# A change to a kernel

A Trainium2 kernel in Tile. Each change is traced through the code before it is run; then its result is given, and at the end why.

## The inputs

From the reference program:

~~~python
D_MODEL = 1024
BATCH = 1
SEQ = 1024
DEPTH = 1
DEC_BATCH = 8
DEC_SEQ = 4
PAST_LEN = 512
PAGE_SIZE = 128
MIX_WIDTH = D_MODEL
ATTN_WIDTH = MIX_WIDTH // 2
SSM_WIDTH = MIX_WIDTH - ATTN_WIDTH
HEAD_DIM = 64
N_HEADS = ATTN_WIDTH // HEAD_DIM
SSM_GROUP = 16
N_GROUPS = SSM_WIDTH // SSM_GROUP
STATE_DIM = 64
D_FF = 4 * D_MODEL
PLE_DIM = 256
Q_BLOCK = 128
IN_WIDTH = 3 * ATTN_WIDTH + N_HEADS + SSM_WIDTH
ALPHA = (2.0 * DEPTH) ** 0.25
BETA = (8.0 * DEPTH) ** -0.25
LN_EPS = 1e-5
FGATE_BIAS = 3.0
DT_MIN = 1e-3
DT_MAX = 1e-1
NEG_INF = -1e30
kernel_name = "fox_s5_parallel_heads_deepnorm_step"
~~~

The reference program's inputs, by name, type and shape:

~~~text
x_prompt: float32 [1, 1024, 1024]
x_sample: float32 [8, 4, 1024]
cache_k: float32 [1, 40, 128, 8, 64]
cache_v: float32 [1, 40, 128, 8, 64]
cache_logf: float32 [1, 40, 128, 8]
state_re: float32 [1, 8, 32, 64]
state_im: float32 [1, 8, 32, 64]
page_table: int32 [8, 4]
p_prompt: float32 [1, 1, 1024, 256]
p_sample: float32 [1, 8, 4, 256]
ln_in_g: float32 [1024]
ln_in_b: float32 [1024]
w_in: float32 [1, 1024, 2056]
b_f: float32 [1, 8]
lam_re: float32 [1, 32, 64]
lam_im: float32 [1, 32, 64]
log_dt: float32 [1, 32]
b_re: float32 [1, 32, 64, 16]
b_im: float32 [1, 32, 64, 16]
c_re: float32 [1, 32, 16, 64]
c_im: float32 [1, 32, 16, 64]
d_skip: float32 [1, 32, 16]
w_glu: float32 [1, 512, 512]
b_glu: float32 [1, 512]
w_out: float32 [1, 1024, 1024]
ln1_g: float32 [1, 1024]
ln1_b: float32 [1, 1024]
w_up: float32 [1, 1024, 4096]
w_down: float32 [1, 4096, 1024]
w_pe: float32 [1, 256, 1024]
w_pg: float32 [1, 1024, 1024]
b_pg: float32 [1, 1024]
ln2_g: float32 [1, 1024]
ln2_b: float32 [1, 1024]
~~~

## The kernel

This version passes the check below. Parts that the changes do not touch are left out, as marked.

~~~python
from contextlib import ExitStack
import numpy as np
import concourse.bass as bass
import concourse.tile as tile
from concourse import mybir
F32 = mybir.dt.float32
F32R = mybir.dt.float32r
I32 = mybir.dt.int32
U32 = mybir.dt.uint32
AF = mybir.ActivationFunctionType
ALU = mybir.AluOpType
AX = mybir.AxisListType
PSUM = bass.MemoryType.PSUM
DRAM = bass.MemoryType.DRAM
D = 1024
T = 1024
NS = 32
NT = T + NS
KD = D // 128
CH = NT // 3
HN = NT // 2
PC = NT // 4
H = 8
HD = 64
AW = 512
L = 8
NC = T // L
CB = NC + 8
NG = 32
GH = 16
FF = 4096
ALPHA = float(2.0 ** 0.25)
EPS = 1e-5
NEG = -1e30
TWO_PI = 6.283185307179586
MAGIC = 12582912.0
# ... lines 37 to 45 left out
    b4, h, q = r // 32, (r // 4) % 8, r % 4
# ... lines 47 to 60 left out
def fox_s5_step(tc, a, o):
    nc = tc.nc
    V, S, G, PE, SY = nc.vector, nc.scalar, nc.gpsimd, nc.tensor, nc.sync
    ctx = ExitStack()
    def pool(name, bufs=1, stack=ctx, side="left", space=None):
        if space is DRAM:
            return stack.enter_context(tc.tile_pool(name=name, bufs=bufs, space=space))
        kw = {} if space is None else {"space": space}
        return stack.enter_context(tc.tile_pool(name=name, bufs=bufs, side=side, reuse_waits="tile", **kw))
    def tt(e, out, x, y, op):
        e.tensor_tensor(out, x, y, op=op)
    def ts(e, out, x, s1, op0, s2=None, op1=None):
        if op1 is None:
            e.tensor_scalar(out, x, s1, None, op0=op0)
        else:
            e.tensor_scalar(out, x, s1, s2, op0=op0, op1=op1)
    def stt(out, x, s, y, op0, op1):
        V.scalar_tensor_tensor(out=out, in0=x, scalar=s, in1=y, op0=op0, op1=op1)
    def f(x):
        return x.bitcast(F32)
    MUL, ADD, SUB, MAX, MIN = ALU.mult, ALU.add, ALU.subtract, ALU.max, ALU.min
# ... lines 82 to 85 left out
    def psum(name, **bufs):
        if cur:
            cur["ctx"].close()
        cur["ctx"] = ExitStack()
        cur["pool"] = pool(name, stack=cur["ctx"], space=PSUM)
        cur["bufs"] = bufs
    def bank2(name, tag="w"):
        return cur["pool"].tile([128, 2, 512], F32, tag=tag, name=name, bufs=cur["bufs"][tag])
    def bank(name="x", tag="b"):
        return cur["pool"].tile([128, 512], F32, tag=tag, name=name, bufs=cur["bufs"][tag])
    psum("psA", w=2, f=4)
    cst = cp.tile([128, OM], F32, name="cst")
    ident = cst[:, IDENT:IDENT + 128]
    hd = dp.tile([NT, D], F32, name="hd")
    qd = dp.tile([2, AW, NT], F32, name="qd")
    kkd = dp.tile([2, AW, NT], F32, name="kkd")
    vd = dp.tile([NT, AW], F32, name="vd")
    mixd = dp.tile([D, NT], F32, name="mixd")
    ud = dp.tile([4, 128, L * CB], F32, name="ud")
    yd = dp.tile([4, 128, L * CB], F32, name="yd")
    kd = dp.tile([NG, GH, 128], F32, name="kd")
    rld = dp.tile([H, T], F32, name="rld")
    cad = dp.tile([H, 8, T], F32, name="cad")
    pfd = dp.tile([8, H, 512], F32, name="pfd")
    lfd = dp.tile([8, H, 4], F32, name="lfd")
    pcd = dp.tile([64, 512], F32, name="pcd")
    w_in = a["w_in"][0]
    tiles = [(i * 128, 128) for i in range(8)] + [(T, NS)]
    mh = cp.tile([128, 1], F32, name="mh")
    V.memset(mh, -0.5)
    def tok_rows(prompt, sample, t0, r):
        return prompt[t0:t0 + r] if t0 < T else sample
    x_p, x_s = a["x_prompt"][0], a["x_sample"].rearrange("b t d -> (b t) d")
    def col128(vec, n, name, p=cp):
        t = p.tile([128, n], F32, name=name)
        SY.dma_start(out=t, in_=vec.rearrange("(k p) -> p k", p=128))
        return t
    def bcast(vec, name, p):
        t = p.tile([128, D], F32, name=name)
        SY.dma_start(out=t, in_=vec.rearrange("(o d) -> o d", o=1).broadcast_to([128, D]))
        return t
    def split(x, hi, lo, e=V):
        S.copy(hi, x)
        tt(e, lo, x, f(hi), SUB)
    def fold(out, ps, p):
        x = p.tile([NS, 512], F32, tag="fold", name="fold", bufs=1)
        S.copy(x, ps[32:64])
        tt(V, out, x, ps[0:32], ADD)
    def newest(engine):
        return [i for i in nc.cur_bb.bb.instructions if i.engine == engine][-1]
    def load_w(ap, nk=8):
        raw = wp.tile([128, nk, 128], F32, tag="raw", name="raw", bufs=2)
        SY.dma_start(out=raw, in_=ap.rearrange("(k p) c -> p k c", p=128))
        hi = wp.tile([128, nk, 128], F32R, tag="whi", name="whi", bufs=2)
        lo = wp.tile([128, nk, 128], F32R, tag="wlo", name="wlo", bufs=2)
        S.copy(hi, raw)
        tt(V, lo, raw, f(hi), SUB)
        return hi, lo
    def mm3(outs, w, x, nk):
        whi, wlo = w
        xhi, xlo = x
        for out, c0, n in outs:
            for k in range(nk):
                for i, (wt, xt) in enumerate(((whi, xhi), (whi, xlo), (wlo, xhi))):
                    PE.matmul(out, lhsT=wt[:, k], rhs=xt[:, k, c0:c0 + n],
                              start=(k == 0 and i == 0), stop=(k == nk - 1 and i == 2))
    def dense(w, x, nk, n=CH, last=CH):
        p2, p1 = bank2("mm2"), bank("mm1")
        mm3([(p2[:, 0, :n], 0, n), (p2[:, 1, :n], n, n), (p1[:, :last], 2 * n, last)], w, x, nk)
        return p2[:, :, :n], p1[:, :last]
    def ln_norm(p, halves, r):
        st = p.tile([128, 2, 6], F32, tag="lnst", name="st", bufs=3)
        for j, x in enumerate(halves):
            V.bn_stats(out=st[:r, j, :], in_=x)
        mv = p.tile([128, 2], F32, tag="lnmv", name="mv", bufs=3)
        V.bn_aggr(out=mv[:r], in_=st[:r])
        rs = p.tile([128, 1], F32, tag="lnrs", name="rs", bufs=3)
        ts(V, rs[:r], mv[:r, 1:2], EPS, ADD)
        tt(G, rs[:r], rs[:r], mh[:r], ALU.pow)
        nb = p.tile([128, 1], F32, tag="lnnb", name="nb", bufs=3)
        stt(nb[:r], mv[:r, 0:1], -1.0, rs[:r], MUL, MUL)
        return nb, rs
    hctx = ExitStack()
    hp = pool("hT", stack=hctx)
    hhi = hp.tile([128, KD, NT], F32R, name="hhi")
    hlo = hp.tile([128, KD, NT], F32R, name="hlo")
    with ExitStack() as st0:
        lp = pool("ln0", stack=st0, side="right")
        def load_x(i):
            t0, r = tiles[i]
            xt = lp.tile([128, D], F32, tag="x", name="xt", bufs=4)
            SY.dma_start(out=xt[:r], in_=tok_rows(x_p, x_s, t0, r))
            return xt
        hts = []
        def prep(i):
            xt = xts[i] if i < len(xts) else load_x(i)
            r = tiles[i][1]
            nb, rs = ln_norm(lp, [xt[:r, :512], xt[:r, 512:]], r)
            ht = lp.tile([128, D], F32, tag="h", name="ht", bufs=3)
            S.activation(out=ht[:r], in_=xt[:r], func=AF.Identity, scale=rs[:r], bias=nb[:r])
            tt(V, ht[:r], ht[:r], g_b[:r], MUL)
            hr = lp.tile([128, D], F32, tag="hr", name="hr", bufs=4)
            tt(G if i else V, hr[:r], ht[:r], b_b[:r], ADD)
            hts.append(hr)
# ... lines 190 to 193 left out
        zero = lp.tile([128, 512], F32R, name="zero")
# ... lines 195 to 198 left out
        wvh = lp.tile([128, KD, AW], F32R, name="wvh")
        wvl = lp.tile([128, KD, AW], F32R, name="wvl")
        prep(0)
        for k in range(0, KD, 2):
            raw = lp.tile([128, 2, AW], F32, tag="rawv", name="rawv", bufs=4)
# ... lines 204 to 206 left out
        for i, (t0, r) in enumerate(tiles):
# ... lines 208 to 218 left out
            if thin:
                xx = lp.tile([128, KD, 2 * NS], F32R, name="xx")
# ... lines 221 to 234 left out
            vs = lp.tile([128, AW], F32, tag="v", name="vs", bufs=2)
# ... lines 236 to 255 left out
    with ExitStack() as st1:
# ... lines 257 to 259 left out
        def bc(x, shape, *axes):
            for ax in axes:
                x = x.unsqueeze(ax)
            return x.broadcast_to(shape)
        def small(name):
            return sc.tile([128, NG], F32, name=name)
        def flip(name="xps"):
            return bank(name, "f")
        lamt = sc.tile([64, 2, 64], F32, name="lamt")
# ... lines 269 to 273 left out
        lam = sc.tile([128, 2, NG], F32, name="lam")
# ... lines 275 to 278 left out
        def exp_acc(x, name):
            n, r, q = small(name + "n"), small(name + "r"), small(name + "q")
            ni = sc.tile([128, NG], I32, name=name + "i")
# ... lines 282 to 300 left out
        def wrap(x, name):
            n, r = small(name + "n"), small(name + "r")
            ts(V, n, x, 1.0 / TWO_PI, MUL, MAGIC, ADD)
            ts(V, n, n, MAGIC, SUB)
            stt(r, n, -C1, x, MUL, ADD)
            stt(r, n, -C2, r, MUL, ADD)
            stt(r, n, -C3, r, MUL, ADD)
            ts(V, r, r, 3.1415925, MIN, -3.1415925, MAX)
            return r
        hpi = sc.tile([128, 1], F32, name="hpi")
# ... lines 311 to 321 left out
        pr = sc.tile([128, 9, NG], F32, name="pr")
        pi = sc.tile([128, 9, NG], F32, name="pi")
# ... lines 324 to 327 left out
        ta = sc.tile([128, 4, NG], F32, name="ta")
# ... lines 329 to 353 left out
        bbr, bbi = (sc.tile(sh, F32, name=n) for n in ("bbr", "bbi"))
        bri = ep.tile([128, 2, NG, GH], F32, tag="e", name="bri")
        bre, bim = bri[:, 0], bri[:, 1]
        tc1 = ep.tile(sh, F32, tag="kt", name="tc1", bufs=1)
# ... lines 358 to 366 left out
        p1, p2 = (sc.tile([128, 9, NG], F32, name=n) for n in ("p1", "p2"))
        q1, q2 = (sc.tile([128, L, NG], F32, name=n) for n in ("q1", "q2"))
# ... lines 369 to 378 left out
        crr, cii = (sc.tile([128, NG, GH], F32, name=n) for n in ("crr", "cii"))
        for dst, nm in ((crr, "c_re"), (cii, "c_im")):
            ct = ep.tile([128, 4, 2, HD], F32, tag="e", name="ct")
# ... lines 382 to 387 left out
        h0 = sc.tile([128, 8, NG], F32, name="h0")
        h0w = sc.tile([128, 8, NG], F32, name="h0w")
        for dst, order in ((h0, ("state_re", "state_im")), (h0w, ("state_im", "state_re"))):
            t = ep.tile([128, 2, 2, HD], F32, tag="e", name="h0t")
# ... lines 392 to 397 left out
        fs = sc.tile([128, 8, NG], F32, name="fs")
        a4 = sc.tile([128, 2, NG], F32, name="a4")
# ... lines 400 to 406 left out
        hlast = sc.tile([128, NG], F32, name="hlast")
# ... lines 408 to 414 left out
        fr, fh, fl_ = (sc.tile([128, 16], F32, name=n) for n in ("fr", "fh_", "fl_"))
        fhr = sc.tile([128, 16], F32R, name="fhr")
        m8p = sc.tile([128, 16], F32, name="m8p")
# ... lines 418 to 426 left out
        def tables(m):
            tcos = sp.tile(sh, F32, tag="tcos", name="tcos")
            tsin = sp.tile(sh, F32, tag="tsin", name="tsin")
            q = slice(4 * m, 4 * m + 4)
            t1, t2 = (sp.tile(sh, F32, tag=n, name=n) for n in ("ra", "rb"))
            tt(V, t1, bc(fh[:, q], sh, 2), bc(iota, sh, 1), MUL)
            tt(V, t2, bc(fl_[:, q], sh, 2), bc(iota, sh, 1), MUL)
            n = sp.tile(sh, F32, tag="rc", name="rn")
# ... lines 435 to 444 left out
        dsk = sc.tile([128, 8], F32, name="dsk")
# ... lines 446 to 449 left out
        def operators(m):
            gs = slice(8 * m, 8 * m + 8)
            def outer(x, y, n):
                xb = x[:, gs].unsqueeze(2).broadcast_to([128, 8, n, GH])
                yb = y[:, :, gs].rearrange("p j g -> p g j").unsqueeze(3).broadcast_to([128, 8, n, GH])
                return xb, yb
            pt_ = sp.tile([128, 8, 9, GH], F32, tag="pts", name="pts", bufs=2)
            tmp = sp.tile([128, 8, 9, GH], F32, tag="cat", name="cat", bufs=1)
# ... lines 458 to 461 left out
            ab = sp.tile([128, 8, L, GH], F32, tag="ab", name="ab", bufs=1)
            abt = sp.tile([128, 8, L, GH], F32, tag="cat", name="abt", bufs=1)
# ... lines 464 to 466 left out
            q_ = sp.tile([128, 8, 128], F32, tag="qt", name="qt", bufs=2)
# ... lines 468 to 473 left out
            bs = sp.tile([128, 8, 32], F32, tag="bs", name="bs")
# ... lines 475 to 484 left out
            ks = sp.tile([128, 2, 128], F32, tag="ks", name="ks", bufs=1)
# ... lines 486 to 491 left out
            tp = sp.tile([128, 8, 128], F32, tag="toep", name="toep", bufs=2)
# ... lines 493 to 497 left out
        def chunks(w):
            for c in range(3):
                ps = bank("mmc", ptag[0])[:, :CH]
                mm3([(ps, c * CH, CH)], w, (hhi, hlo), KD)
                yield c, ps
        u_t = {}
        def project_u(m):
# ... lines 505 to 509 left out
            us = sp.tile([128, L, CB], F32, tag="us", name="us", bufs=1)
# ... lines 511 to 519 left out
            ut = sp.tile([128, 8, CB], F32, tag="ut", name="ut", bufs=2)
# ... lines 521 to 524 left out
        def mixer(m):
            ut, q_, pt_, tp = u_t.pop(m), qt.pop(m), pts.pop(m), toep.pop(m)
            q4 = slice(4 * m, 4 * m + 4)
            xs = sp.tile([128, 4, 2, CB], F32, tag="xs", name="xs")
# ... lines 529 to 540 left out
            xa, xb, ra, rb = (sp.tile(sh, F32, tag=n, name=n) for n in ("xa", "xb", "ra", "rb"))
# ... lines 542 to 547 left out
            rm = sp.tile(sh, F32, tag="rc", name="rm")
# ... lines 549 to 555 left out
            hs = sp.tile([128, 4, 2, NC + 1], F32, tag="hs", name="hs")
            G.memset(hs[:, :, :, 0:1], 0.0)
            ha, hb = (sp.tile(sh, F32, tag=n, name=n) for n in ("ra", "rb"))
            ra, rb = (sp.tile(sh, F32, tag=n, name=n) for n in ("rc", "rd"))
# ... lines 560 to 571 left out
            yg = sp.tile([128, 8, CB], F32, tag="us", name="yg")
# ... lines 573 to 591 left out
        idx = sc.tile([32, 1], I32, name="idx")
        SY.dma_start(out=idx, in_=pt32)
        pf = ep.tile([32, 128, H], F32, tag="e", name="pf")
        G.indirect_dma_start(out=pf.rearrange("n t h -> n (t h)"), out_offset=None,
                             in_=a["cache_logf"][0].rearrange("n t h -> n (t h)"),
                             in_offset=bass.IndirectOffsetOnAxis(ap=idx.bitcast(U32), axis=0))
        pfh = ep.tile([32, H, 128], F32, tag="e", name="pfh")
# ... lines 599 to 601 left out
        c2 = ep.tile([64, 2, 512], F32, tag="e", name="c2")
        SY.dma_start(out=c2[:, 0], in_=pfd.rearrange("b h t -> (b h) t"))
        G.memset(c2[:, 1], 1.0)
        pc = ep.tile([64, 512], F32, tag="e", name="pc")
        V.tensor_tensor_scan(out=pc, data0=c2[:, 1], data1=c2[:, 0], initial=0.0, op0=MUL, op1=ADD)
# ... lines 607 to 611 left out
        rawf = sp.tile([128, KD, H], F32, tag="ra", name="rawf")
        SY.dma_start(out=rawf, in_=w_in[:, 3 * AW:3 * AW + H].rearrange("(k p) c -> p k c", p=128))
        wf = sp.tile([128, KD, 40], F32R, tag="xs", name="wf")
# ... lines 615 to 617 left out
        bf = sc.tile([8, 1], F32, name="bf")
        SY.dma_start(out=bf, in_=a["b_f"].rearrange("o h -> h o"))
        fx = ep.tile([8, 3, CH], F32, tag="e", name="fx")
# ... lines 621 to 632 left out
        A, B, C, Dd = (sp.tile([128, 72], F32, tag=t, name=n) for n, t in
# ... lines 634 to 649 left out
        lf = ep.tile([8, NT], F32, tag="e", name="lf")
# ... lines 651 to 661 left out
        one = sp.tile([8, T], F32, tag="qt", name="one", bufs=2)
        G.memset(one, 1.0)
        c_ = ep.tile([8, T], F32, tag="e", name="csum")
        V.tensor_tensor_scan(out=c_, data0=one, data1=lf[:, 0:T], initial=0.0, op0=MUL, op1=ADD)
        cx = ep.tile([128, T], F32R, tag="e", name="cx")
# ... lines 667 to 673 left out
        ks_t = cp.tile([128, 4, NS], F32, name="kst")
        qs_t = cp.tile([128, 4, NS], F32, name="qst")
        def project_k(m):
            w = load_w(w_in[:, AW + 128 * m:AW + 128 * (m + 1)])
            ke = ep.tile([128, NT], F32, tag="e", name="ke")
            for c, ps in chunks(w):
                cs_ = slice(c * CH, (c + 1) * CH)
                kh = ep.tile([128, CH], F32R, tag="eh", name="kh")
                kl = ep.tile([128, CH], F32R, tag="el", name="kl")
# ... lines 683 to 689 left out
            for u in range(3):
                p2_ = flip()
                if u < 2:
                    kt = ep.tile([128, 4, 128], F32, tag="kt", name="kt", bufs=1)
# ... lines 694 to 700 left out
                else:
                    kt = ep.tile([NS, 128], F32, tag="kts", name="kts", bufs=1)
                    S.copy(kt, p2_[0:NS, 0:128])
                    SY.dma_start(out=a["o_ks"][:, cs_], in_=kt)
        def project_q(m):
            w = load_w(w_in[:, 128 * m:128 * (m + 1)])
            for c, ps in chunks(w):
                cs_ = slice(c * CH, (c + 1) * CH)
                qh = ep.tile([128, CH], F32R, tag="eh", name="qh")
                ql = ep.tile([128, CH], F32R, tag="el", name="ql")
                S.mul(qh, ps, -0.125)
                stt(ql, ps, -0.125, f(qh), MUL, SUB)
                SY.dma_start(out=qd[0, 128 * m:128 * m + 128, cs_], in_=f(qh))
                SY.dma_start(out=qd[1, 128 * m:128 * m + 128, cs_], in_=f(ql))
            tt(G, qs_t[:, m], f(qh[:, CH - NS:CH]), f(ql[:, CH - NS:CH]), ADD)
        def last_states():
            so = ep.tile([128, 4, 128], F32, tag="kt", name="so", bufs=1)
            ps = flip()
            for u in range(2):
                PE.transpose(ps[:, u * 128:u * 128 + 128], fs[:, 4 * u:4 * u + 4].rearrange("p b g -> p (b g)"), ident)
            PE.transpose(ps[0:NG, 256:384], hlast, ident)
            S.copy(so[:, 0:2].rearrange("p u c -> p (u c)"), ps[:, 0:256])
            S.copy(so[0:NG, 2], ps[0:NG, 256:384])
            for ri, nm in enumerate(("re", "im")):
                cs_ = slice(ri * 64, ri * 64 + 64)
                G.dma_start(out=a["o_s%ss" % nm].rearrange("(u b) g p -> (b g) u p", u=2), in_=so[:, 0:2, cs_])
                G.dma_start(out=a["o_s%sp" % nm], in_=so[0:NG, 2, cs_])
# ... lines 728 to 744 left out
    def slot(j, d=F32R):
        return (h1x, h1b)[j // 2].tile([128, 2 * L * CB], d, tag=f"u{j}", name="u", bufs=1)
    msk = aq_.tile([128, 512], F32, name="msk", bufs=1)
# ... lines 748 to 750 left out
    def loads(h):
        hs_ = slice(h * 64, h * 64 + 64)
        qa = aq_.tile([128, T], F32R, tag="qa", name="qa")
        qb = aq_.tile([68, T], F32R, tag="qb", name="qb")
        ka = aq_.tile([128, T], F32R, tag="ka", name="ka")
        kb = aq_.tile([68, T], F32R, tag="kb", name="kb")
# ... lines 757 to 764 left out
    def vload(h):
        vs_[h] = ap_.tile([128, 8, HD], F32, tag="vr", name="vr")
        SY.dma_start(out=vs_[h], in_=vd[0:T].rearrange("(i p) c -> p i c", p=128)[:, :, h * 64:h * 64 + 64])
    def weights(h):
        qa, qb, ka, kb = ins_.pop(h)
        nm = ap_.tile([128, 8], F32, tag="nm", name="nm")
        for i in range(8):
            W = 128 * (i + 1)
# ... lines 773 to 775 left out
            if nb == 2:
                nm1 = ap_.tile([128, 1], F32, tag="nm1", name="nm1")
# ... lines 778 to 788 left out
            pr_ = ap_.tile([128, 512 * nb], F32, tag=f"row{nb}", name="row", bufs=4)
# ... lines 790 to 794 left out
    def values(h):
        hs_ = slice(h * 64, h * 64 + 64)
        vr = vs_.pop(h)
        vv = ap_.tile([128, 8, 2, HD], F32R, tag="vv", name="vv")
        V.tensor_copy(vv[:, :, 0], vr)
        tt(G, vv[:, :, 1], vr, f(vv[:, :, 0]), SUB)
        for u in range(2):
            po = bank("po", "o")
            for j in range(4 * u + 4):
                i0 = max(j, 4 * u)
                n = 512 * (u + 1) - 128 * i0
                t = bank("tw", "t")[:, 0:n]
                for i in range(i0, 4 * u + 4):
                    PE.transpose(t[:, (i - i0) * 128:(i - i0) * 128 + 128], rows[h, i][:, j * 128:j * 128 + 128], ident)
                ph = ap_.tile([128, 512], F32R, tag="ph", name="ph", bufs=3)[:, 0:n]
                pl = ap_.tile([128, 512], F32R, tag="pl", name="pl", bufs=3)[:, 0:n]
                pe = ap_.tile([128, 512], F32, tag="pe", name="pe", bufs=4)[:, 0:n]
                S.copy(pe, t)
                V.tensor_copy(ph, pe)
                tt(G, pl, pe, f(ph), SUB)
                o = po[:, 512 - n:512]
                v = vv[:, j].rearrange("p a d -> p (a d)")
                PE.matmul(o, lhsT=v, rhs=ph, start=(j == 0), stop=False, skip_group_check=True)
                PE.matmul(o, lhsT=v, rhs=pl, start=False, stop=(j == 4 * u + 3), skip_group_check=True)
                yield
            ol = ap_.tile([64, 512], F32, tag="ol", name="ol", bufs=1)
            S.copy(ol, po[64:128])
            oh = ap_.tile([64, 512], F32, tag="oh", name="oh", bufs=2)
            tt(V, oh, po[0:64], ol, ADD)
            SY.dma_start(out=mixd[hs_, u * 512:u * 512 + 512], in_=oh)
    bg, bgt = [], [0.0, 0.0]
    def fill(t):
        bgt[1] += t
        while bg and bgt[0] < bgt[1]:
            x = next(bg[0], None)
            if x is None:
                bg.pop(0)
            else:
                bgt[0] += x
    def sample(bp):
        def page():
            t = bp.tile([128, AW], F32, tag="pg", name="pg", bufs=6)
            i, z = todo.pop(0)
            if z == "cache_k":
                pvs[i] = SY.value_load(idr[0:1, i:i + 1], min_val=0, max_val=a["cache_k"].shape[1] - 1)
            pv = pvs[i] if z == "cache_k" else pvs.pop(i)
            SY.dma_start(out=t, in_=a[z][0][bass.DynSlice(pv, 1)].rearrange("n t h d -> (n t) (h d)"))
            pages.append(t)
# ... lines 843 to 847 left out
        idr = bp.tile([1, 32], I32, name="idr", bufs=1)
# ... lines 849 to 853 left out
        l4 = bp.tile([64, 2, 4], F32, name="l4", bufs=1)
        SY.dma_start(out=l4[:, 0], in_=lfd.rearrange("b h t -> (b h) t"))
        G.memset(l4[:, 1], 1.0)
        V.tensor_tensor_scan(out=cc[:, 512:516], data0=l4[:, 1], data1=l4[:, 0], initial=0.0, op0=MUL, op1=ADD)
# ... lines 858 to 863 left out
        oT = bp.tile([128, 4, NS], F32, name="oT", bufs=1)
        pages, pvs = [], {}
        todo = [(16 * half + b4 * 4 + g, z) for half in range(2) for z in ("cache_k", "cache_v")
                for g in range(4) for b4 in range(4)]
        for _ in range(6 - 1):
            page()
        yield 0.0
        for half in range(2):
            sel = cst[0:64, SEL + half * 128:SEL + half * 128 + 128]
            ps = bank("ssm", "f")
            PE.matmul(ps, lhsT=sel, rhs=nc_[:, 0:512], start=True, stop=False, skip_group_check=True)
            for g in range(4):
                kT = slot(2 + g % 2, F32)[:, 0:2048].rearrange("p (a b c) -> p a b c", a=4, b=4)
                for b4 in range(4):
                    kp = pages.pop(0)
                    if todo:
                        page()
                    t = bank("tk", "f").rearrange("p (k c) -> p k c", k=4)
                    for hp_ in range(4):
                        PE.transpose(t[:, hp_], kp[:, hp_ * 128:hp_ * 128 + 128], ident)
                    if b4 % 2:
                        V.tensor_copy(kT[:, b4], t)
                    else:
                        S.copy(kT[:, b4], t)
                    yield 0.45
                for hp_ in range(4):
                    for b4 in range(4):
                        PE.matmul(ps[b4 * 32:b4 * 32 + 32, g * 128:g * 128 + 128], lhsT=qbd[:, half * 4 + b4, hp_],
                                  rhs=kT[:, b4, hp_], start=False, stop=(g == 3 and hp_ == 3),
                                  tile_position=(0, b4 * 32), skip_group_check=True)
                yield 0.95
            pn = bank("ssn", "f")[:, 0:8]
            PE.matmul(pn[:, 4:8], lhsT=sel, rhs=cc[:, 512:516], start=True, stop=False, skip_group_check=True)
            PE.matmul(pn[:, 0:4], lhsT=sel, rhs=nc_[:, 512:516], start=False, stop=False, skip_group_check=True)
            for b4 in range(4):
                rows = slice(b4 * 32, b4 * 32 + 32)
                b = half * 4 + b4
                for hp_ in range(4):
                    last = hp_ == 3 and b4 == 3
                    PE.matmul(pn[rows, 0:4], lhsT=qbd[:, b, hp_], rhs=ks_t[:, hp_, 4 * b:4 * b + 4], start=False,
                              stop=last, tile_position=(0, b4 * 32), skip_group_check=True)
            yield 0.9
            cq = bp.tile([128, 4], F32, tag="cq", name="cq")
            tt(V, cq, pn[:, 4:8], cst[:, QM:QM + 4], MUL)
            cq1 = bp.tile([128, 1], F32, tag="cq1", name="cq1")
# ... lines 909 to 911 left out
            nm = bp.tile([128, 1], F32, tag="nm", name="nm")
            V.tensor_reduce(out=nm, in_=p, axis=AX.X, op=MAX, negate=True)
            ll = bp.tile([128, 1], F32, tag="ll", name="ll")
            S.activation(out=p, in_=p, func=AF.Exp, bias=nm, accum_out=ll)
            V.reciprocal(ll, ll)
            ts(V, p, p, ll, MUL)
            yield 0.0
            t = bank("tpp", "f")
            for g in range(4):
                PE.transpose(t[:, g * 128:g * 128 + 128], p[:, g * 128:g * 128 + 128], ident)
            S.copy(pT.rearrange("p g c -> p (g c)"), t)
            pe = bp.tile([128, 8, 4], F32, tag="pe", name="pe")
# ... lines 924 to 927 left out
            pnT = bp.tile([32, 128], F32, tag="pnT", name="pnT")
            S.copy(pnT, t[0:32, 0:128])
            yield 0.6
            po = bank("po", "f")
            for g in range(5):
                vps = [pages.pop(0) for b4 in range(4)] if g < 4 else [vsm] * 4
                for b4 in range(4):
                    rows = slice(b4 * 32, b4 * 32 + 32)
                    PE.matmul(po[rows], lhsT=pT[:, g, rows] if g < 4 else pnT[:, rows], rhs=vps[b4],
                              start=(g == 0), stop=(g == 4), tile_position=(0, b4 * 32), skip_group_check=True)
                for _ in range(4):
                    if todo:
                        page()
                yield 0.95
            om = bp.tile([128, AW], F32, tag="om", name="om", bufs=1)
            tt(V, om, po, om_c, MUL)
            t = bank("tpo", "f")
            for hp_ in range(4):
                PE.matmul(t[:, hp_ * 16:hp_ * 16 + 16], lhsT=om[:, hp_ * 128:hp_ * 128 + 128],
                          rhs=cst[:, OS:OS + 16], start=(hp_ == 0), stop=(hp_ == 3), skip_group_check=True)
            yield 0.3
            S.copy(oT[:, :, half * 16:half * 16 + 16], t[:, 0:64].rearrange("p (k c) -> p k c", k=4))
        SY.dma_start(out=mixd[0:AW, T:NT].rearrange("(k p) c -> p k c", p=128), in_=oT)
    NB = L * CB
    ys = []
    for n in range(2):
        gp.tile([128, NB], F32, tag="sg", name="sg", bufs=2)
    gp.tile([128, NT], F32, tag="mo", name="mo")
    def load_y(m):
        t = gp.tile([128, NB], F32, tag="yf", name="yf", bufs=4)
        if m < 3:
            SY.dma_start(out=t, in_=yd[m])
        else:
            for g in range(8):
                SY.dma_start(out=t[g * 16:g * 16 + 16].rearrange("p (l c) -> p l c", l=L),
                             in_=yd[m].rearrange("(l h) (g c) -> g h l c", l=L, g=8)[g])
        ys.append(t)
    def glu():
        def load_g(m):
            raw, hi, lo = (wp.tile([128, 4, 256], d, tag=t, name=t, bufs=2)
                           for t, d in (("raw", F32), ("whi", F32R), ("wlo", F32R)))
            SY.dma_start(out=raw, in_=a["w_glu"][0][:, 256 * m:256 * m + 256].rearrange("(k p) c -> p k c", p=128))
            split(raw, hi, lo, V)
            return hi, lo
        w = [load_g(0), load_g(1)]
        yield 0.0
        y = []
        for m in range(4):
            if m % 2 == 0:
                sl = [slot(m + j).rearrange("p (m n) -> p m n", m=2) for j in range(2)]
            y.append([x[:, m % 2] for x in sl])
            split(ys[m], *y[m])
            yield 0.0
        for m in range(4):
            hi, lo = (x[:, :, m % 2 * 128:m % 2 * 128 + 128] for x in w[m // 2])
            sg = gp.tile([128, NB], F32, tag="sg", name="sg", bufs=2)
# ... lines 984 to 991 left out
            for (c0, n), ps in zip(cuts, pgs):
                if m:
                    ps = bank("mmg", "f")
                    for k in range(4):
                        for i, (wt, xt) in enumerate(((hi, 0), (hi, 1), (lo, 0))):
                            PE.matmul(ps[:, :n], lhsT=wt[:, k], rhs=y[k][xt][:, c0:c0 + n], start=(k == 0 and i == 0), stop=(k == 3 and i == 2))
                S.activation(out=sg[:, c0:c0 + n], in_=ps[:, :n], func=AF.Tanh, scale=0.5, bias=bglu[:, m:m + 1])
                yield 1.85 if m else 0.0
            ts(V, sg, sg, 0.5, MUL, 0.5, ADD)
            mo = gp.tile([128, NT], F32, tag="mo", name="mo")
            yv = yf.rearrange("p (l c) -> p c l", l=L)
            sv = sg.rearrange("p (l c) -> p c l", l=L)
            tt(V, mo[:, 0:T].rearrange("p (c l) -> p c l", l=L), yv[:, 0:NC], sv[:, 0:NC], MUL)
            tt(V, mo[:, T:NT].rearrange("p (b t) -> p b t", t=4), yv[:, NC:CB, 4:8], sv[:, NC:CB, 4:8], MUL)
            SY.dma_start(out=mixd[AW + 128 * m:AW + 128 * m + 128], in_=mo)
        gctx.close()
    ahead = (x for h in range(H) for x in weights(h))
    def steps(n):
        for _ in range(n):
            next(ahead, None)
# ... lines 1012 to 1019 left out
    lsum = ap_.tile([128, H, 12], F32, name="lsum", bufs=1)
    fill(1e-3)
    vload(0)
    for i in range(4):
        steps(1)
        fill(5)
        if i == 1:
            loads(1)
    for h in range(H - 1):
        for j, _ in enumerate(values(h)):
            if j < 4 or j % 2:
                steps(1)
            fill(.08 if h < 4 else .3)
            if j == 2:
                vload(h + 1)
            if j == 3 and h + 2 < H:
                loads(h + 2)
    vals = values(H - 1)
    for j in range(4):
        next(vals)
        steps(1)
        fill(.3)
# ... lines 1042 to 1047 left out
    def load_wo(k, p, q, e=V):
        hi, lo = (p.tile([128, D], F32R, name=f"wo{n}{k}") for n in "hl")
        raw = q.tile([128, D], F32, tag="raw" if q is wp else "z", name="rawo", bufs=2 if q is wp else 3)
        SY.dma_start(out=raw, in_=a["w_out"][0][k * 128:(k + 1) * 128])
        split(raw, hi, lo, e)
        wo[k] = hi, lo
    for k in range(4, 8):
# ... lines 1055 to 1058 left out
    def load_mx(i):
        mx = wp.tile([128, KD, 128], F32, tag="raw", name="mx", bufs=2)
        t0, r = tiles[i]
        SY.dma_start(out=mx[:, 4:8, :r], in_=mixv[:, 4:8, t0:t0 + r])
        return mx, [wp.tile([128, KD, 128], F32R, tag=t, name=t, bufs=2) for t in ("whi", "wlo")]
    def half(i, k0):
# ... lines 1065 to 1071 left out
        lo = mh_[:, ks_, r:2 * r] if t0 == T else ml_[:, ks_, :r]
        tt(V, lo, mx[:, ks_, :r], f(mh_[:, ks_, :r]), SUB)
        for k in range(k0, k0 + 4):
            for c, ps in enumerate(pss[i]):
                cs_ = slice(c * 512, (c + 1) * 512)
                for j, (x, w) in enumerate(((mh_, wo[k][0]), (mh_, wo[k][1]), (ml_, wo[k][0]))):
                    if t0 == T:
                        if j < 2:
                            n = 2 * r - r * j
                            PE.matmul(ps[:n], lhsT=x[:, k, :n], rhs=w[:, cs_], start=(k == 4 and j == 0), stop=(k == 3),
                                      skip_group_check=True)
                        continue
# ... lines 1084 to 1086 left out
    def load_rb(i, rb=None):
        t0, r = tiles[i]
        if t0 < T:
            rb = wop.tile([128, 4, 128], F32, tag="rb", name="rb", bufs=2) if rb is None else rb
            rbs[i] = rb
            for j in range(2):
                SY.dma_start(out=rb[j * 64:j * 64 + 64, :, :r],
                             in_=rld.rearrange("(k j) t -> j k t", j=2)[j:j + 1, :, t0:t0 + r].broadcast_to([64, 4, r]))
    def load_at(i):
        t0, r = tiles[i]
        mx = mxs[i][0]
        SY.dma_start(out=mx[:, 0:4, :r], in_=mixv[:, 0:4, t0:t0 + r])
        if t0 < T:
            rb = rbs.pop(i)
            tt(V, mx[:, 0:4, :r], mx[:, 0:4, :r], rb[:, :, :r], MUL)
    rl = ap_.tile([128, H, 8], F32, name="rl", bufs=1)
# ... lines 1103 to 1106 left out
    rlt = ap_.tile([64, 128], F32, name="rlt", bufs=1)
    S.copy(rlt, t)
    SY.dma_start(out=rld.rearrange("h (i c) -> (h i) c", c=128), in_=rlt)
    for i in range(2):
        load_rb(i, ap_.tile([128, 512], F32, tag="row1", name="rb", bufs=4).rearrange("p (k n) -> p k n", k=4))
# ... lines 1112 to 1127 left out
    ub = {(kh, 0): [h1p.tile([128, 4, HN], F32R, name=f"u{n}{kh}") for n in "hl"] for kh in range(2)}
    pend = []
    def gate(w, th, tag):
        pss = []
        for c in range(2):
            ps = bank("mmg", tag)[:, 0:PC]
            for k in range(KD):
                xh, xl = (x[:, k % 4, c * PC:(c + 1) * PC] for x in ub[k // 4, th])
                for n, (wt, xt) in enumerate(((w[0], xh), (w[0], xl), (w[1], xh))):
                    PE.matmul(ps, lhsT=wt[:, k], rhs=xt, start=(k == 0 and n == 0), stop=(k == KD - 1 and n == 2))
            pss.append(ps)
        return pss
    def finish():
        z, t0, r = pend.pop(0)
        u_ = op.tile([128, KD, 128], F32, tag="u", name="u", bufs=1)
# ... lines 1143 to 1160 left out
    for n, i in enumerate(order):
        t0, r = tiles[i]
        ht = op.tile([128, D], F32, tag="ht", name="ht")
# ... lines 1164 to 1176 left out
        z = op.tile([128, D], F32, tag="z", name="z", bufs=3)
# ... lines 1178 to 1195 left out
    accd = [dp.tile([128, NT], F32, name=f"accd{i}") for i in range(KD)]
    gd = [dp.tile([128, 7 if i < FF // 512 - 1 else 4, 2, HN], F32, name=f"gd{i}") for i in range(FF // 512)]
    tctx = ExitStack()
    tp_ = pool("comb", stack=tctx, side="right")
    tb = {j: [tp_.tile([128, 4, HN], F32R, name=f"t{n}{j}") for n in "hl"] for j in (3, 0, 1, 2)}
    with ExitStack() as st1:
        pp = pool("gate", stack=st1)
        def load_we(m):
            raw, hi, lo = (pp.tile([128, 2, 128], d, tag=n, name=n, bufs=2) for n, d in (("wer", F32), ("weh", F32R), ("wel", F32R)))
            SY.dma_start(out=raw, in_=a["w_pe"][0][:, 128 * m:128 * m + 128].rearrange("(k p) c -> p k c", p=128))
            split(raw, hi, lo)
            return hi, lo
        pet = [pp.tile([128, 2, NT], F32R, name=f"pet{n}") for n in "hl"]
        def embed():
            praw = [wp.tile([128, 4, 256], F32, tag="raw", name="praw", bufs=2) for j in range(2)]
            ps_ = pp.tile([NS, 256], F32, name="ps_")
# ... lines 1212 to 1222 left out
        for m in range(8):
            w = load_w(a["w_pg"][0][:, 128 * m:128 * m + 128]) if m > 1 else wg[m]
            if m < 4:
                x, y = [pp.tile([128, 2, HN], F32, tag=f"x{j}", name="x") for j in range(2)]
            sg = pp.tile([128, NT], F32, tag="sg", name="sgp", bufs=2)
# ... lines 1228 to 1238 left out
            h1 = pp.tile([128, 2, HN], F32, tag="h1", name="h1t", bufs=1)
# ... lines 1240 to 1258 left out
    def sums(p, x11, x12, x21, x22, n):
        s1, s2, s3, s4 = (p.tile([128, 4 if p is up_ else n, 128], F32, tag=f"s{j}", name="s")[:, 0:n] for j in range(4))
        tt(G, s1, x21, x22, ADD)
        tt(G, s2, s1, x11, SUB)
        tt(G, s3, x11, x21, SUB)
        tt(G, s4, x12, s2, SUB)
        return s1, s2, s3, s4
    def ring(p, x, n, bufs, e=V):
        x_ = p.tile([128, 2, 4 if p is up_ else n, 128], F32R, tag="a", name="a", bufs=bufs)[:, :, 0:n]
        split(x, x_[:, 0], x_[:, 1], e)
        return x_[:, 0], x_[:, 1]
    def wraw():
        return (wp.tile([128, 8, 128], d, tag=t, name=t, bufs=2)
                for t, d in (("raw", F32), ("whi", F32R), ("wlo", F32R)))
    def product(ps, w, x, n, start):
        for k in range(n):
            for j, (wt, xt) in enumerate(((w[0], x[0]), (w[0], x[1]), (w[1], x[0]))):
                for p in range(2):
                    PE.matmul(ps[:, p, :PC], lhsT=wt[:, k], rhs=xt[:, k, p * PC:(p + 1) * PC],
                              start=(start and k == 0 and j == 0), stop=(k == n - 1 and j == 2), skip_group_check=True)
    psum("psU", a=1, c=1, b=2)
    xs_ = (ub[0, 0], tb[1], ub[1, 0], tb[0], tb[2], ub[1, 1], tb[3])
    NP_ = FF // 256
    NG_ = NP_ // 2
    P1, P6, P7, P5, P2, P3, P4, P8 = range(8)
    pacc, gn = {}, [0]
    dnctx = ExitStack()
    def xslot():
        n = (6, 7, 0, 1, 8, 9, 2, 3, 10, 11, 4, 5)[gn[0] % 12]
        gn[0] += 1
        return dn.tile([128, 2, 2, HN], F32R, tag=f"x{n}", name="x")
    def put(gr, c):
        xx = xslot()
        SY.dma_start(out=f(xx[:, 1]), in_=gd[gr][:, c])
        yield
        S.copy(xx[:, 0], f(xx[:, 1]))
        tt(V, xx[:, 1], f(xx[:, 1]), f(xx[:, 0]), SUB)
        yield xx[:, 0], xx[:, 1]
    PO = (P1, P2, P3, P5, P7, P6, P4)
    def q(x, fh, dh):
        return x.rearrange("p (f k h) c -> p f k h c", f=2, k=2)[:, fh, :, dh]
    def dload(gr, m, w=None):
        raw, hi, lo = w or wraw()
        for j, z in enumerate((2 * gr, 2 * gr + NP_)):
            for dh in range(2):
                d0 = (4 * dh + m) * 128
                SY.dma_start(out=q(raw, j, dh),
                             in_=a["w_down"][0][z * 128:z * 128 + 256, d0:d0 + 128].rearrange("(k p) c -> p k c", p=128))
        return raw, hi, lo
    def accload(m):
        for u in range(2):
            SY.dma_start(out=pacc[m][:, P2 + 2 * u:P4 + 2 * u], in_=accd[m + 4 * u].rearrange("p (a n) -> p a n", a=2))
    def dsums(p, w, bufs, ss=None):
        raw, hi, lo = w
        if ss is None:
            ss = sums(p, q(raw, 0, 0), q(raw, 1, 0), q(raw, 0, 1), q(raw, 1, 1), 2)
        s4, s1, s3, s2 = (ring(p, ss[j], 2, bufs, G) for j in (3, 0, 2, 1))
        x11, x12, x22 = ((q(hi, fh, dh), q(lo, fh, dh)) for fh, dh in ((0, 0), (1, 0), (1, 1)))
        return (P1, x11), (P2, x12), (P3, s4), (P5, s1), (P7, s3), (P6, s2), (P4, x22)
    with ExitStack() as st1:
        up_ = pool("up", stack=st1)
        up_.tile([128, 4, HN], F32, tag="e4", name="e4")
        for _ in range(2):
            up_.tile([128, KD, 128], F32, tag="raw", name="raw1", bufs=2)
        for n in ("p1", "p5", "u2", "v"):
            up_.tile([128, HN], F32, tag=n, name=n)
        for j in range(4):
            up_.tile([128, 4, 128], F32, tag=f"s{j}", name="s")
        for _ in range(5):
            up_.tile([128, 2, 4, 128], F32R, tag="a", name="a", bufs=5)
        for i in range(NP_):
            r0, hi, lo = wraw()
            p1, p5, u2, v = (up_.tile([128, HN], F32, tag=n, name=n) for n in ("p1", "p5", "u2", "v"))
            c4, e4 = (up_.tile([128, 4, HN], F32, tag=n, name=n) for n in ("c4", "e4"))
            r1 = up_.tile([128, KD, 128], F32, tag="raw", name="raw1", bufs=2)
# ... lines 1334 to 1344 left out
            def pv_(x):
                return x.rearrange("p (a n) -> p a n", a=2)
# ... lines 1347 to 1396 left out
            pacc[0] = dn.tile([128, 4 * L * CB], F32, name="pacc0")[:, 0:8 * HN].rearrange("p (j n) -> p j n", j=8)
            for n in range(12):
                dn.tile([128, 2, 2, HN], F32R, tag=f"x{n}", name="x")
# ... lines 1400 to 1406 left out
            with tc.manual_schedule(engines={mybir.EngineType.Activation, mybir.EngineType.DVE}):
                for c in "wp4ps5p6ppppab":
                    if c == "p":
                        xs_[PO[len(xs_)]] = next(st.pop(0))
                    elif c == "w":
                        split(*w)
                        ss = sums(up_, *(q(w[0], fh, dh) for fh, dh in ((0, 0), (1, 0), (0, 1), (1, 1))), 2)
                    elif c == "s":
# ... lines 1415 to 1425 left out
    pacc.update({m: pap.tile([128, 8, HN], F32, name=f"pacc{m}") for m in (1, 2, 3)})
    acc = [pacc[m % 4][:, P2 + m // 4 * 2:P4 + m // 4 * 2].rearrange("p a n -> p (a n)") for m in range(KD)]
    def combine(m):
        x = pacc[m]
        for n, (o, z) in enumerate(((P6, P1), (P2, P1), (P3, P5), (P7, P6), (P3, P6), (P4, P7), (P8, P5), (P8, P7))):
            tt((V, G, G, V, V, V, G, G)[n], x[:, o], x[:, o], x[:, z], ADD)
    def combine_dma(m, step):
        x = pacc[m]
        for o0, o1, z in (((P6, P2, P1), (P3, P8, P5)), ((P7, P3, P6),), ((P4, P8, P7),))[step]:
            G.dma_start(out=x[:, o0:o1 + 1:o1 - o0], in_=x[:, z].unsqueeze(1).broadcast_to([128, 2, HN]), accum_op=ADD)
    for gr in range(NG_ - 1):
# ... lines 1437 to 1441 left out
        for m in range(4):
            if gr or m:
                if gr == 0:
                    accload(m)
                split(*wn)
                ws = dsums(dw, wn, 4)
            if gr == NG_ - 2:
                for j in range(m):
                    combine_dma(j, m - 1 - j)
            if gr and m == 0:
                with tc.issue_after(newest(mybir.EngineType.Activation)):
                    for j in (P6, P4):
                        xs_[j] = next(xs_[j])
            for x in due:
# ... lines 1456 to 1464 left out
            with ExitStack() as st1:
# ... lines 1466 to 1469 left out
                else:
                    wn = w1
            for n, (j, w) in enumerate(ws):
                ps = bank2("pd", "b")
                product(ps, w, xs_[j], 2, True)
                o = pacc[m][:, j].rearrange("p (a n) -> p a n", a=2)
                if gr == 0 and j < P2:
                    S.copy(o, ps[:, :, :PC])
                else:
                    tt(V, o, ps[:, :, :PC], o, ADD)
                if m == 3 and n < 2 and st:
                    nx.append(st.pop(0))
                    next(nx[-1])
# ... lines 1483 to 1490 left out
    for m in range(4):
# ... lines 1492 to 1495 left out
        raw, hi, lo = dload(NG_ - 1, m, w) if m else wn
        split(raw, hi, lo, G if m == 3 else V)
        ws.append([[(q(hi, fh, dh), q(lo, fh, dh)) for fh in range(2)] for dh in range(2)])
    psum("psL", w=3, b=2)
    with ExitStack() as st1:
        lp = pool("ln2", 2, stack=st1)
        gb = f(xslot()).rearrange("p a k n -> p (a k n)")[:, 0:2 * D].rearrange("p (a n) -> p a n", a=2)
        for j, x in enumerate((a["ln2_g"][0], a["ln2_b"][0])):
            SY.dma_start(out=gb[:, j, 0:D], in_=x.rearrange("(o d) -> o d", o=1).broadcast_to([128, D]))
        g_b, b_b = gb[:, 0, 0:D], gb[:, 1, 0:D]
        late, zs = [], []
        for c0, c1, ts_ in ((792, NT, (7, 8)), (HN, 792, (5, 6)), (256, HN, (2, 3, 4)), (0, 256, (0, 1))):
            th = c0 // HN
            pst = [bank2("psf") for i in ts_]
            st = [lp.tile([128, 2, 6], F32, tag=f"st{n}", name="st") for n in range(len(ts_))]
            def transposes(k):
                for i, ps, x in zip(ts_, pst, st):
                    t0, r = tiles[i]
                    PE.transpose(ps[:r, k // 4, (k % 4) * 128:(k % 4) * 128 + 128], acc[k][:, t0:t0 + r], ident)
                    if k % 4 == 3:
                        V.bn_stats(out=x[:r, k // 4, :], in_=ps[:r, k // 4])
            ms = (0, 4, 1, 5, 2, 6, 3, 7) if c1 == NT else range(KD)
            mst = ExitStack()
            if c1 == NT:
                mst.enter_context(tc.manual_schedule(engines={mybir.EngineType.DVE}))
            for n, m in enumerate(ms):
                ps = bank("mml")[:, :c1 - c0]
                for fh in range(2):
                    w, x = ws[m % 4][m // 4][fh], xs_[th][fh]
                    for k in range(2):
                        for j, (wt, xt) in enumerate(((w[0], x[0]), (w[0], x[1]), (w[1], x[0]))):
                            PE.matmul(ps, lhsT=wt[:, k], rhs=xt[:, k, c0 - th * HN:c1 - th * HN],
                                      start=(fh + k + j == 0), stop=(fh + k == 2 and j == 2))
                o = acc[m][:, c0:c1]
                tt(V, o, ps, o, ADD)
                if c1 == NT and n == 1:
                    combine_dma(2, 2)
                if c1 == NT and n == 4:
                    combine(3)
                if n > 1:
                    transposes(ms[n - 2])
            transposes(ms[KD - 2])
            transposes(ms[KD - 1])
            mst.close()
            nr = []
            for i, x in zip(ts_, st):
                r = tiles[i][1]
                mv, rs, nb = (lp.tile([128, n], F32, tag=f"{t}{i % 3}", name=t) for t, n in (("mv", 2), ("rs", 1), ("nb", 1)))
# ... lines 1544 to 1563 left out
                    def affine(z=z, o=o, r=r):
                        for h in range(2):
                            d = slice(512 * h, 512 * h + 512)
                            tt(V, z[:r, d], z[:r, d], g_b[:r, d], MUL)
                            tt(G, z[:r, d], z[:r, d], b_b[:r, d], ADD)
                        SY.dma_start(out=o, in_=z[:r])
# ... lines 1570 to 1587 left out
_INS = ["x_prompt", "x_sample", "cache_k", "cache_v", "cache_logf", "state_re", "state_im", "page_table",
# ... lines 1589 to 1591 left out
_OUTS = [("o_yp", (T, D), (1, T, D)), ("o_ys", (NS, D), (8, 4, D)),
# ... lines 1593 to 1596 left out
def kernel(**inputs):
# ... lines 1598 to 1601 left out
    for name in _INS + ["consts"]:
# ... lines 1603 to 1606 left out
        a[name] = nc.dram_tensor(f"in_{name}_dram", x.shape, mybir.dt.from_np(x.dtype), kind="ExternalInput").ap()
    for name, shape, _ in _OUTS:
        a[name] = nc.dram_tensor(f"out_{name}_dram", shape, F32, kind="ExternalOutput").ap()
# ... lines 1610 to 1614 left out
~~~

## The check

Each version is built for the chip and then run in the instruction-level simulator with its race detector on. The run must end, and the outputs must be finite and agree with the reference within bounds. A version can fail by a data race, a semaphore race, a deadlock, NaN or inf, wrong values, a read of memory that it has not written, or a refusal by the build. The simulator fills memory that was never written with NaN and refuses most reads of bytes that still belong to an earlier tile. Tile gives a tile its slot at its first write; tiles of one tag take their slots in the order in which the code first writes them, while other ready work may be reordered; a deadlock over slots is found when the kernel is built.

## Change 1, to the kernel above

~~~diff
--- before.py
+++ after.py
@@ -887,7 +887,7 @@
                         S.copy(kT[:, b4], t)
                     yield 0.45
                 for hp_ in range(4):
-                    for b4 in range(4):
+                    for b4 in reversed(range(4)):
                         PE.matmul(ps[b4 * 32:b4 * 32 + 32, g * 128:g * 128 + 128], lhsT=qbd[:, half * 4 + b4, hp_],
                                   rhs=kT[:, b4, hp_], start=False, stop=(g == 3 and hp_ == 3),
                                   tile_position=(0, b4 * 32), skip_group_check=True)
@@ -931,14 +931,14 @@
             po = bank("po", "f")
             for g in range(5):
                 vps = [pages.pop(0) for b4 in range(4)] if g < 4 else [vsm] * 4
-                for b4 in range(4):
+                for b4 in reversed(range(4)):
                     rows = slice(b4 * 32, b4 * 32 + 32)
                     PE.matmul(po[rows], lhsT=pT[:, g, rows] if g < 4 else pnT[:, rows], rhs=vps[b4],
                               start=(g == 0), stop=(g == 4), tile_position=(0, b4 * 32), skip_group_check=True)
                 for _ in range(4):
                     if todo:
                         page()
-                yield 0.95
+                yield 1.9
             om = bp.tile([128, AW], F32, tag="om", name="om", bufs=1)
             tt(V, om, po, om_c, MUL)
             t = bank("tpo", "f")
@@ -1029,7 +1029,7 @@
         for j, _ in enumerate(values(h)):
             if j < 4 or j % 2:
                 steps(1)
-            fill(.08 if h < 4 else .3)
+            fill(.35 if h < 4 else .6)
             if j == 2:
                 vload(h + 1)
             if j == 3 and h + 2 < H:
@@ -1038,7 +1038,7 @@
     for j in range(4):
         next(vals)
         steps(1)
-        fill(.3)
+        fill(.6)
     steps(1)
     qctx.close()
     h1p = pool("h1", stack=h1ctx, side="right")
@@ -1425,10 +1425,10 @@
     pap = pool("pacc", stack=dctx)
     pacc.update({m: pap.tile([128, 8, HN], F32, name=f"pacc{m}") for m in (1, 2, 3)})
     acc = [pacc[m % 4][:, P2 + m // 4 * 2:P4 + m // 4 * 2].rearrange("p a n -> p (a n)") for m in range(KD)]
-    def combine(m):
+    def combine(m, n):
         x = pacc[m]
-        for n, (o, z) in enumerate(((P6, P1), (P2, P1), (P3, P5), (P7, P6), (P3, P6), (P4, P7), (P8, P5), (P8, P7))):
-            tt((V, G, G, V, V, V, G, G)[n], x[:, o], x[:, o], x[:, z], ADD)
+        for o, z in ((P6, P1), (P2, P1), (P7, P6), (P3, P5), (P3, P6), (P4, P7), (P8, P5), (P8, P7))[2 * n:2 * n + 2]:
+            tt(V, x[:, o], x[:, o], x[:, z], ADD)
     def combine_dma(m, step):
         x = pacc[m]
         for o0, o1, z in (((P6, P2, P1), (P3, P8, P5)), ((P7, P3, P6),), ((P4, P8, P7),))[step]:
@@ -1494,7 +1494,7 @@
             x = xslot().rearrange("p a k n -> p (a k n)")
             w = f(rws[m - 2]), *(x[:, z * 1024:z * 1024 + 1024].rearrange("p (k c) -> p k c", c=128) for z in range(2))
         raw, hi, lo = dload(NG_ - 1, m, w) if m else wn
-        split(raw, hi, lo, G if m == 3 else V)
+        split(raw, hi, lo)
         ws.append([[(q(hi, fh, dh), q(lo, fh, dh)) for fh in range(2)] for dh in range(2)])
     psum("psL", w=3, b=2)
     with ExitStack() as st1:
@@ -1514,7 +1514,7 @@
                     PE.transpose(ps[:r, k // 4, (k % 4) * 128:(k % 4) * 128 + 128], acc[k][:, t0:t0 + r], ident)
                     if k % 4 == 3:
                         V.bn_stats(out=x[:r, k // 4, :], in_=ps[:r, k // 4])
-            ms = (0, 4, 1, 5, 2, 6, 3, 7) if c1 == NT else range(KD)
+            ms = (0, 4, 1, 5, 3, 7, 2, 6) if c1 == NT else range(KD)
             mst = ExitStack()
             if c1 == NT:
                 mst.enter_context(tc.manual_schedule(engines={mybir.EngineType.DVE}))
@@ -1530,8 +1530,8 @@
                 tt(V, o, ps, o, ADD)
                 if c1 == NT and n == 1:
                     combine_dma(2, 2)
-                if c1 == NT and n == 4:
-                    combine(3)
+                if c1 == NT and n < 4:
+                    combine(3, n)
                 if n > 1:
                     transposes(ms[n - 2])
             transposes(ms[KD - 2])
~~~

### Trace

1. The hunks in order.
   - a) `sample`, scores: `for b4 in reversed(range(4))` around matmuls into `ps[b4*32:...]`. Tag "f" PSUM bank, tile positions (0, 96) down to (0, 0).
   - b) `sample`, values: the same reversal for `po[rows]` and `vps[b4]`; the yielded budget goes from 0.95 to 1.9.
   - c) The main loop's fill goes from .08/.3 to .35/.6.
   - d) The fill in the last head goes from .3 to .6.
   - e) `combine(m, n)`: pairs reordered, two per call, all on VectorE.
   - f) `split(raw, hi, lo)` for m == 3 has its subtract on V instead of G.
   - g) `ms` for the first column pass becomes (0, 4, 1, 5, 3, 7, 2, 6). It touches acc, `pst` PSUM tiles and `st`.
   - h) `combine(3, n)` is called at n = 0..3 instead of `combine(3)` at n == 4.

2. Hunk a. Does reversal break accumulation? The group opens with one matmul over all 128 partitions, `lhsT=sel, rhs=nc_[:, 0:512], start=True`, which writes 512 columns in every quadrant. All following matmuls carry start=False. For g=0, hp_=0 the order is now partitions 96..127, 64..95, 32..63, 0..31. Each adds to its own quadrant in columns 0..127, and the terms of one quadrant keep their order over hp_. For g=3, hp_=3 all four set stop, which has no effect on data. The position (0, b4*32) still equals the output's start partition. All use row tile 0, so the case of different row tiles does not arise. `kT[:, b4]` is written for all four b4 before the nest begins. This closes.

3. Hunk b. At g=0 each of the four matmuls has start=True on a different quadrant: 96, 64, 32, 0. Does one clear another's bits? The Trainium skill's PSUM page says a start clears the bank only over the quadrants written, so the other quadrants keep theirs. g=1..4 accumulate in each. For pages, four are popped, all four matmuls are issued, and only then does `page()` run up to four times. With bufs=6 and 5 held, the pop leaves 1 and the refills bring it back to 5. Each reused slot has its last reader issued before the new write, and that reader needs nothing from a later page. No slot cycle follows from the reversal.

4. Hunks b to d, budgets. `fill(t)` adds t to `bgt[1]` and advances the generators in `bg`, in sequence, while `bgt[0] < bgt[1]`. A yield of 1.9 makes each values step cost more; a larger fill lets more steps run per call. Over 7 heads with 12 yields each (4 + 8), heads 0..3 give 48 × .35 = 16.8 against 3.84, and heads 4..6 give 36 × .6 = 21.6 against 10.8. Could a generator run before its inputs are traced? `sample` is self-contained in its loads, and `glu` reads `ys`; where `bg` is filled and what gates it is partly left out. Both generators stay in order inside `bg`, each "f" bank is consumed within the generator that takes it, and `values` uses tags "o" and "t". A printed line showing a conflict was not found; the left-out lines leave a small doubt.

5. Hunk e. Are the pair dependencies kept?
   - n=0: P6+=P1, P2+=P1.
   - n=1: P7+=P6 (P6 already complete), P3+=P5.
   - n=2: P3+=P6, P4+=P7 (P7 complete).
   - n=3: P8+=P5, P8+=P7.

   The same eight sums as before; only P3+=P5 and P7+=P6 changed places, and they share no operand. Each `x[:, o]` is [128, 528] fp32 in SBUF starting at partition 0, legal for VectorE. Slices 0:2, 2:4, 4:6, 6:8 cover all eight. This closes.

6. Hunk f. The subtract reads `raw` and `f(hi)` and writes `lo`, all SBUF, legal on VectorE. The readers are the later matmuls through `ws`, ordered by tile dependencies. This closes.

7. Hunk h. Is pacc[3] complete before its block-3 updates? `combine(3, 0..3)` follows the n=0..3 adds, which touch acc[0], acc[4], acc[1], acc[5]: pacc[0] and pacc[1] only. At n=4, m=3, acc[3] is (P2, P3) of pacc[3]; at n=5, m=7 it is (P4, P8). All combine calls were made by n=3. For pacc[2], `combine_dma(2, 2)` at n=1 adds P7 into P4 and P8; acc[2] now comes at n=6 and acc[6] at n=7, later than before. Under manual DVE scheduling the code order of the V instructions respects this. No fault.

8. Hunk g, the transposes. The question is whether the statistics still see full rows. The lines are `PE.transpose(ps[:r, k // 4, (k % 4) * 128:(k % 4) * 128 + 128], acc[k]...)` and `if k % 4 == 3: V.bn_stats(out=x[:r, k // 4, :], in_=ps[:r, k // 4])`. The trigger is k alone, not a count of finished blocks.

   With the old order, k=3 came after 0, 1, 2 and k=7 after 4, 5, 6. The new order by hand, for tiles 7 and 8 (c0=792, c1=1056):
   - n=2: transposes(0), ps[:, 0, 0:128].
   - n=3: transposes(4), ps[:, 1, 0:128].
   - n=4: transposes(1), ps[:, 0, 128:256].
   - n=5: transposes(5), ps[:, 1, 128:256].
   - n=6: transposes(3), ps[:, 0, 384:512], then bn_stats over ps[:r, 0], all 512 columns.
   - n=7: transposes(7), ps[:, 1, 384:512], then bn_stats over ps[:r, 1].
   - after the loop: transposes(2), then transposes(6).

   Who writes columns 256:384 of bank half 0 before the n=6 bn_stats? Only transposes(2), traced two calls later. The same holds for half 1 with transposes(6).

9. Does anything else fill these columns? `pst = [bank2("psf") for i in ts_]` takes fresh tiles from the new "psL" pool, and this is the first column pass. No memset or start-matmul covers them. Dependencies follow code order, so the read is not made to wait for the later transpose; that transpose instead waits for the read. The bytes were in PSUM banks used by earlier tiles ("pd", for example) in closed pools, so bn_stats reads 128 columns of a tile not yet written. The manual DVE schedule keeps bn_stats at this point; nothing moves it behind transposes(2). The other three passes use `range(KD)`, where 3 follows 2 and 7 follows 6.

10. Weighing. The bn_stats read of columns 256:384 occurs on every schedule, for both tiles and both halves. The check refuses such a read before the wrong mean and variance could reach an output. The budget change in step 4 is only a possible earlier trouble with no printed support. The forecast is a refused read of unwritten or stale PSUM; NaN or wrong values would be how it showed if the read were let through.

Verdict before the run: it reads memory that it has not written, or goes out of bounds (chance of passing: 3 in 100).

### Result

The version read memory that it had not written, or went out of bounds.

~~~text
RuntimeError: Attempt to read data for psum tensor psf_16142 (id: 762) accessed memory that's potentially conflicting with
  - tk_5809 (line 95, 
~~~

## Trying a fix

Steps 8 and 9 found it: psf_16142 (id 762) is a `pst` tile read by `bn_stats` before `transposes(2)` or `transposes(6)` fills it. The old owner named is tk_5809, made at line 95, the return of `bank`; there the message is cut. The trigger must follow `ms`.

~~~diff
--- before.py
+++ after.py
@@ -1513,5 +1513,5 @@
                     t0, r = tiles[i]
                     PE.transpose(ps[:r, k // 4, (k % 4) * 128:(k % 4) * 128 + 128], acc[k][:, t0:t0 + r], ident)
-                    if k % 4 == 3:
+                    if k == [j for j in ms if j // 4 == k // 4][-1]:
                         V.bn_stats(out=x[:r, k // 4, :], in_=ps[:r, k // 4])
             ms = (0, 4, 1, 5, 3, 7, 2, 6) if c1 == NT else range(KD)
~~~

In the first pass the statistics now follow blocks 2 and 6, when all 512 columns of each half are transposed; the other passes keep 3 and 7. `ms` is bound before the first call. Both reads still fall inside the manual VectorE schedule, after the loop as in the passing kernel, and no tile is added. What remains is a fault hidden behind the refused read, in the split `combine` or in later passes; the traced order shows none. Chance of passing: 91 in 100.

The patched version passed the check.

The run confirms that tying `bn_stats` to the last block of its half in `ms` removes the refused read and that no second fault lay behind it in this check; the patched version was not run on a chip. The patch cures the fault and gives up no part of the change: `bn_stats` of the first pass stands after the loop, as in the passing kernel. The forecast's "Both reads" are four, two halves of two tiles. The reversals, the larger fills and the split `combine` passed only together.

## Why change 1 failed

The rule comes from the check: most reads of bytes that still belong to an earlier tile are refused, and this one by `bn_stats` was. Waits follow the order of the code, so none makes a read wait for a write that comes later in it. Before the change the order (0, 4, 1, 5, 2, 6, 3, 7) protected these lines, because it put 3 and 7 last in their halves.

By the code a chip would be harmed too (not run): VectorE would take the statistics of each half over 512 columns of which 128 are stale, with no error.

The trace in hindsight. Steps 8 and 9 decided it, and they hold. Step 3 is false in its page count: at g == 4 nothing is popped, yet `page()` runs up to four times, so in half 0 the list grows from 5 to 9 pages with 6 slots, and three of the new pages wait for slots whose readers come later in the code. The kernel that passed does the same, and the reversal does not change it. Step 4 rested on the left-out filling of `bg`; the patched version keeps the budgets, the reversals and the `combine` changes, so its pass settles that doubt for this check.

To carry over. When a loop's visiting order is permuted, look for actions inside it keyed to an index value, such as `k % 4 == 3`, that stand for "the last of its group", and confirm that this index is still visited last in its group, or tie the action to whichever index now is.
